# A change to a kernel

A Trainium2 kernel in Tile for eight cores. Each change is traced through the code before it is run; then its result is given, and at the end why.

## The inputs

From the reference program:

~~~python
D_MODEL = 1024
BATCH = 1
SEQ = 256
DEPTH = 2
N_MEM = 256
EPS = 1e-6
NEG = -1e30
NSA_HEAD_DIM = 64
NSA_HEADS = (D_MODEL // 2) // NSA_HEAD_DIM
NSA_KV_GROUPS = 2
NSA_Q_WIDTH = NSA_HEADS * NSA_HEAD_DIM
NSA_KV_WIDTH = NSA_KV_GROUPS * NSA_HEAD_DIM
L_CMP = 32
D_CMP = 16
CMP_HIDDEN = 2 * NSA_HEAD_DIM
L_SLC = 64
N_SLC_SEL = 16
WINDOW = 512
Q_BLOCK = 128
FORCE_BONUS = 1.0e3
SGU_WIDTH = D_MODEL // 4
SGU_GROUPS = 4
SGU_CHUNK = 128
POOL_WIDTH = D_MODEL // 4
POOL_WINDOWS = (2, 4, 8, 16)
N_BRANCH = 3
IN_SPLITS = (NSA_Q_WIDTH, 6 * NSA_KV_WIDTH, 3 * NSA_HEADS, 2 * SGU_WIDTH, POOL_WIDTH, N_BRANCH * D_MODEL)
IN_WIDTH = NSA_Q_WIDTH + 6 * NSA_KV_WIDTH + 3 * NSA_HEADS + 2 * SGU_WIDTH + POOL_WIDTH + N_BRANCH * D_MODEL
XA_HEADS = 4
XA_HEAD_DIM = 128
XA_WIDTH = XA_HEADS * XA_HEAD_DIM
PEER_HEADS = 8
PEER_KEYS = 128
PEER_EXPERTS = PEER_KEYS * PEER_KEYS
PEER_QDIM = 128
PEER_TOPK = 16
PEER_BLOCK = 128
kernel_name = "hybrid_nsa_sgu_pool_peer_block"
~~~

The reference program's inputs, by name, type and shape, before any split over the cores:

~~~text
x: bfloat16 [1, 256, 1024]
mem: bfloat16 [1, 256, 1024]
mix_norm: bfloat16 [2, 1024]
w_in: bfloat16 [2, 1024, 5144]
nsa_q_norm: bfloat16 [2, 64]
nsa_k_norm: bfloat16 [2, 3, 64]
cmp_pe: bfloat16 [2, 2, 32, 64]
cmp_w1: bfloat16 [2, 2, 32, 64, 128]
cmp_w2: bfloat16 [2, 2, 128, 64]
sgu_ln_g: bfloat16 [2, 256]
sgu_ln_b: bfloat16 [2, 256]
sgu_w: bfloat16 [2, 4, 128, 128]
sgu_b: bfloat16 [2, 4, 128]
pool_w: bfloat16 [2, 4, 64, 64]
pool_scale: bfloat16 [2, 256]
lift_a: bfloat16 [2, 512, 1024]
lift_b: bfloat16 [2, 256, 1024]
lift_c: bfloat16 [2, 256, 1024]
w_out: bfloat16 [2, 1024, 1024]
xa_norm: bfloat16 [2, 1024]
mem_norm: bfloat16 [2, 1024]
xa_wq: bfloat16 [2, 1024, 512]
xa_wk: bfloat16 [2, 1024, 512]
xa_wv: bfloat16 [2, 1024, 512]
xa_q_norm: bfloat16 [2, 128]
xa_k_norm: bfloat16 [2, 128]
xa_wo: bfloat16 [2, 512, 1024]
ffn_norm: bfloat16 [2, 1024]
peer_wq: bfloat16 [2, 1024, 1024]
peer_keys1: bfloat16 [2, 128, 64]
peer_keys2: bfloat16 [2, 128, 64]
peer_u: bfloat16 [2, 16384, 1024]
peer_v: bfloat16 [2, 16384, 1024]
~~~

## The kernel

This version passes the check below. Parts that the changes do not touch are left out, as marked.

~~~python
from concourse import bass, mybir
from concourse.kernels.custom_comms.mesh import (
    tile_mesh_allgather_device,
    tile_mesh_alltoall_device,
)
BF = mybir.dt.bfloat16
F16 = mybir.dt.float16
F32 = mybir.dt.float32
U32 = mybir.dt.uint32
A = mybir.ActivationFunctionType
O = mybir.AluOpType
AX = mybir.AxisListType.X
# ... lines 13 to 20 left out
def bc(ap, axis, n):
    ap = ap.unsqueeze(axis)
    shape = list(ap.shape)
    shape[axis] = n
    return ap.to_broadcast(shape)
def kernel(tc, ins, outs):
    nc = tc.nc
    V, S, P, T, Y = nc.vector, nc.scalar, nc.gpsimd, nc.tensor, nc.sync
    pids = {}
    def pid_of(eng):
        if id(eng) not in pids:
            pids[id(eng)] = eng.partition_id()
        return pids[id(eng)]
    with tc.sbuf_pool(name="const", bufs=1) as cp, tc.sbuf_pool(name="wts", bufs=1) as wp, \
            tc.sbuf_pool(name="act", bufs=1) as ap, tc.sbuf_pool(name="wk", bufs=2) as kp, \
            tc.psum_pool(name="ps", bufs=1) as pp:
        def ps(shape, dt=F32, tag="a", bufs=None):
            return pp.tile(shape, dt, name="ps_" + tag, tag=tag, bufs=bufs or {"a": 3, "tr": 2, "s": 3}[tag])
# ... lines 39 to 41 left out
        S.dma_start(out=xn[:, 1, :], in_=xsrc[:, 1, :])
        rowsm = cp.tile([16, 128], BF, name="rowsm")
        S.dma_start(out=rowsm[:], in_=ins["mix_norm"].rearrange("l (k p) -> (l k) p", p=128))
        S.preload_act_table_set(LNEXP)
        W = {}
        def load_win(l):
            big = wp.tile([128, 16384], BF, name="bigA", tag="A32")
            W["bigA"] = big
            w = big[:, 0:11808].rearrange("p (k c) -> p k c", k=8)
            src = ins["w_in"][l].rearrange("(k p) c -> p k c", p=128)
            def ld(eng, o, n, col):
                eng.dma_start(out=w[:, :, o:o + n], in_=src[:, :, bass.ds(col, n)])
# ... lines 54 to 72 stand in the diff
        def load_merge(l):
            w = W["in"]
            r = pid_of(Y)
            src = ins["w_in"][l].rearrange("(k p) c -> p k c", p=128)
            for n in range(3):
                Y.dma_start(out=w[:, :, 1092 + 128 * n:1220 + 128 * n], in_=src[:, :, bass.ds(r * 128 + (2072 + 1024 * n), 128)])
# ... lines 79 to 84 stand in the diff
        P.dma_start(out=rows[64:66, :], in_=ins["xa_q_norm"][:, :])
        P.dma_start(out=rows[66:68, :], in_=ins["xa_k_norm"][:, :])
        S.dma_start(out=rows[68:70, 0:64], in_=ins["nsa_q_norm"][:, :])
        S.dma_start(out=rows[68:70, 64:128], in_=ins["nsa_q_norm"][:, :])
        S.dma_start(out=rows[70:72, :], in_=ins["nsa_k_norm"][:, 1:3, :].rearrange("l a d -> l (a d)"))
        P.dma_start(out=rows[72:74, 0:64], in_=ins["nsa_k_norm"][:, 0, :])
        rq = pid_of(P)
        P.dma_start(out=rows[74:76, 64:128], in_=ins["pool_scale"][:, bass.ds((rq // 2) * 64, 64)])
        for l in range(2):
            for c in range(2):
# ... lines 95 to 105 stand in the diff
        V.memset(mneg[:], 0.0)
        P.affine_select(out=mneg[:], in_=mneg[:], pattern=[[-1, 128]], compare_op=O.is_ge, fill=NEG, base=0, channel_multiplier=1)
        cneg = cp.tile([128, 2, 15], BF, name="cneg")
        V.memset(cneg[:], 0.0)
        P.affine_select(out=cneg[:], in_=cneg[:], pattern=[[128, 2], [-16, 15]], compare_op=O.is_ge, fill=NEG, base=-31, channel_multiplier=1)
        cmask = cp.tile([128, 2, 15], F32, name="cmask")
        V.memset(cmask[:], 1.0)
        P.affine_select(out=cmask[:], in_=cmask[:], pattern=[[128, 2], [-16, 15]], compare_op=O.is_ge, fill=0.0, base=-31, channel_multiplier=1)
        ones = cp.tile([128, 128], F32, name="ones")
        V.memset(ones[:], 1.0)
        onesb = cp.tile([1, 64], BF, name="onesb")
        V.memset(onesb[:], 1.0)
        bones = cp.tile([128, 128], F32, name="bones")
# ... lines 119 to 136 left out
        V.tensor_reduce(out=mblk[:], in_=idf[:].rearrange("p (h t) -> p h t", h=4), axis=AX, op=O.add)
# ... lines 138 to 146 left out
        V.reciprocal(icnt[:], icnt[:])
        def rstd_from(out, in_, n):
            S.activation(out=out, in_=in_, func=A.Ln, bias=eps[0:out.shape[0], 0:1], scale=1.0 / n)
            S.activation(out=out, in_=out, func=A.Exp, scale=-0.5)
        H = ap.tile([128, 8, 2, 256], F16, name="H0", tag="H")
        s0 = wp.tile([128, 4096], F32, name="s0", tag="pq")
# ... lines 153 to 170 stand in the diff
        V.tensor_copy(colsm[:], pt[:])
        onesB = cp.tile([128, 128], BF, name="onesB")
# ... lines 173 to 193 stand in the diff
                              mybir.DependencyInfo(mybir.DependencyClass.NoSync, mybir.DependencyReason.DATA), reason="order")
        def split(hi, lo, src, tmp_src=None):
            V.tensor_copy(hi, src)
            if lo is not None:
                V.tensor_tensor(lo, src, hi, O.subtract)
        def gelu(out, src_ps, shape, tag):
            p, n = shape
            t = kp.tile([128, 320], F32, name="g_t", tag="g_t")[0:p, 0:n]
            S.activation(out=t, in_=src_ps, func=A.Square)
            V.scalar_tensor_tensor(t, t, 1.0 / C_GELU, src_ps, O.add, O.mult)
            V.tensor_scalar(t, t, -25.0 / C_GELU, None, O.max)
            S.activation(out=t, in_=t, func=A.Exp, scale=-S_GELU * C_GELU)
            S.activation(out=t, in_=t, func=A.Ln, bias=one1[0:p, 0:1])
            S.activation(out=t, in_=t, func=A.Exp, scale=-1.0)
            V.tensor_tensor(out, src_ps, t, O.mult)
        def norm_T(x, gain, hi, lo):
            d = F32 if lo is not None else BF
            sq = kp.tile([128, 8, 32], d, name="n_sq", tag="n_sq", bufs=1)
# ... lines 212 to 215 left out
            for k in range(8):
                T.matmul(p[:], lhsT=(ones if lo is not None else onesB)[:], rhs=sq[:, k, :], start=k == 0, stop=k == 7)
            r = kp.tile([128, 32], F32, name="n_r", tag="n_r")
            rstd_from(r[:], p[:], 1024)
            if lo is None:
                V.tensor_tensor(hi, xg[:], bc(r[:], 1, 8), O.mult)
# ... lines 222 to 234 stand in the diff
            for c in range(2):
                w1 = ins["cmp_w1"][l, c]
                for b in range(2):
                    Y.dma_start(out=cw[64 * b:64 * b + 64, c], in_=w1[16 * b:16 * b + 16].rearrange("a d e -> d a e"))
            W["cmp1"] = cw
            c2 = wp.tile([128, 2, 64], BF, name="cmp2", tag="cmp2")
            Y.dma_start(out=c2[:], in_=ins["cmp_w2"][l].rearrange("c e d -> e c d"))
            W["cmp2"] = c2
            sw = wp.tile([128, 128], BF, name="sguw", tag="sguw")
            Y.dma_start(out=sw[:], in_=ins["sgu_w"][l, bass.ds(r // 2, 1), :, :].rearrange("a t s -> (a t) s"))
            W["sguw"] = sw
            sb = wp.tile([1, 128], BF, name="sgub", tag="sgub")
# ... lines 247 to 260 left out
        def load_b(l):
            big = wp.tile([128, 16384], BF, name="bigB", tag="B32")
# ... lines 263 to 269 left out
        def load_c(l):
            t = wp.tile([128, 8, 1024], BF, name="pq", tag="pq")
            Y.dma_start(out=t[:], in_=ins["peer_wq"][l].rearrange("(k p) c -> p k c", p=128))
            W["pq"] = t
            kn = wp.tile([128, 128], BF, name="pkn", tag="pkn")
            Y.dma_start(out=kn[:, 0:64], in_=ins["peer_keys1"][l])
            Y.dma_start(out=kn[:, 64:128], in_=ins["peer_keys2"][l])
            W["pkn"] = kn
# ... lines 278 to 284 left out
        def mem_prep():
            mn = memT["mn"]
            S.activation(out=junk, in_=mn[:], func=A.Square, accum_out=st[:, 2:3])
            rstd_from(st[:, 3:4], st[:, 2:3], 1024)
            mh = s0[:, 3072:4096]
            V.tensor_scalar(mh, mn[:], st[:, 3:4], None, O.mult)
            m = ap.tile([128, 8, 128], F32, name="memT")
            for k in range(0, 8, 2):
                p = ps([128, 256], tag="tr")
                for j in range(2):
                    T.transpose(p[:, j * 128:j * 128 + 128], mh[:, (k + j) * 128:(k + j + 1) * 128], idf[:])
                V.tensor_copy(m[:, k:k + 2, :], p[:].rearrange("p (a b) -> p a b", a=2))
            memT["m"] = m
        def kv_load(l):
            r = pid_of(Y)
            wkv = ap.tile([128, 2, 8, 128], BF, name="wkv", tag="h4" if l else "x4")
            memT[l] = wkv
            for i, nm in enumerate(("xa_wk", "xa_wv")):
                Y.dma_start(out=wkv[:, i], in_=ins[nm][l].rearrange("(k p) c -> p k c", p=128)[:, :, bass.ds((r // 2) * 128, 128)])
        def kv_prep(l):
            np_ = 2 if l == 0 else 1
            DT = F32 if l == 0 else F16
            wkv = memT[l]
            m = memT["m"]
            mh = ap.tile([128, 8, 2, 128], F16, name="mhT", tag="PO")
            for k in range(8):
                V.tensor_scalar(mh[:, k, 0, :], m[:, k, :], col(G_MEM + 8 * l + k), None, O.mult)
                if np_ == 2:
                    V.scalar_tensor_tensor(mh[:, k, 1, :], m[:, k, :], col(G_MEM + 8 * l + k), mh[:, k, 0, :], O.mult, O.subtract)
            pk = ps([128, 128], tag="s")
            pv = ps([128, 128], tag="s")
            n = 8 * np_
            for i in range(n):
                k, j = divmod(i, np_)
                T.matmul(pk[:], lhsT=wkv[:, 0, k, :], rhs=mh[:, k, j, :], start=i == 0, stop=i == n - 1)
            for i in range(n):
                k, j = divmod(i, np_)
                T.matmul(pv[:], lhsT=mh[:, k, j, :], rhs=wkv[:, 1, k, :], start=i == 0, stop=i == n - 1)
            kv = ap.tile([128, 2, 128], DT, name="kvp", tag="kvp")
            V.tensor_copy(kv[:, 1, :], pv[:])
            sq = kp.tile([128, 128], F32, name="kv_sq", tag="kv_sq", bufs=1)
            S.activation(out=sq[:], in_=pk[:], func=A.Square)
            p2 = ps([128, 128], tag="s")
            T.matmul(p2[:], lhsT=ones[:], rhs=sq[:], start=True, stop=True)
            rs = kp.tile([128, 128], F32, name="kv_r", tag="kv_r", bufs=1)
            rstd_from(rs[:], p2[:], 128)
            V.scalar_tensor_tensor(kv[:, 0, :], pk[:], col(66 + l), rs[:], O.mult, O.mult)
            kvr = ap.tile([128, 8, 2, 128], DT, name="kvr", tag="kvr1" if l else "kvr")
            tile_mesh_allgather_device(tc, kvr[:].rearrange("p r a b -> p r (a b)"), kv[:].rearrange("p a b -> p (a b)"),
# ... lines 334 to 343 stand in the diff
                    p = ps([128, 8, 128], BF, tag="tr")
                    for k in range(8):
# ... lines 346 to 352 stand in the diff
            for a in range(0, 16, 4):
                Y.dma_start(out=vt[:, a:a + 4, :], in_=ins["peer_v"][l, a * 128:(a + 4) * 128, :].rearrange("(a p) d -> p a d", p=128))
            UT["vt"] = vt
        def layer(l, H, X, Hr=None):
            np_ = 2 if l == 0 else 1
            DT, ident, SQ, BON, ON = (F32, idf, F32, bones, ones) if l == 0 else (F16, idh, BF, bonesB, onesB)
            w = W["in"]
            rv = pid_of(V)
            def hmm(out, lhsT, hsrc=None):
                n = 8 * np_
                for i in range(n):
                    k, j = divmod(i, np_)
                    if hsrc is None:
                        rhs = H[:, k, j, :] if l == 0 else Hr[:, :, k, :]
                    else:
                        rhs = hsrc[:, k, j, :]
                    T.matmul(out, lhsT=lhsT(k), rhs=rhs, start=i == 0, stop=i == n - 1)
            def hmm_nat(out, hsrc, lo, hi, rhs):
                n = 8 * np_
                for i in range(n):
                    k, j = divmod(i, np_)
                    T.matmul(out, lhsT=hsrc[:, k, j, lo:hi], rhs=rhs(k), start=i == 0, stop=i == n - 1)
            def headnorm(pz, gain, name):
                sq = kp.tile([128, 256], SQ, name="h_sq", tag="h_sq", bufs=1)
                S.activation(out=sq[:], in_=pz[:], func=A.Square)
                p2 = ps([128, 256], tag="s")
                T.matmul(p2[:], lhsT=BON[:], rhs=sq[:], start=True, stop=True)
                r = kp.tile([128, 256], F32, name="h_r", tag="h_r", bufs=1)
                rstd_from(r[:], p2[:], 64)
# ... lines 382 to 399 stand in the diff
                for b in range(2):
                    sl = slice(64 * b, 64 * b + 64)
                    src = raw[sl, 16 * b:16 * b + 240].rearrange("p (n a) -> p a n", a=16)
# ... lines 403 to 499 stand in the diff
            gelu(vg[:], pv[:], (128, 320), "v")
            bs = kp.tile([128, 6], F32, name="bs", tag="bs")
            V.bn_stats(out=bs[:], in_=vg[:, 0:256])
# ... lines 503 to 505 left out
            rstd_from(rl[:], mv[:, 1:2], 1)
            vn = kp.tile([128, 64], F32, name="vn", tag="vn")
            V.tensor_scalar(vn[:], vg[:, 256:320], mv[:, 0:1], rl[:, 0:1], O.subtract, O.mult)
            V.tensor_tensor(vn[:], vn[:], W["sgugb"][:, 0, :], O.mult)
# ... lines 510 to 530 stand in the diff
            wsum = ap.tile([128, 5, 256], F32, name="wsum", tag="scr12")
            V.tensor_copy(wsum[hi, 4, :], pp_[hi, :])
            prev = wsum[:, 4, :]
# ... lines 534 to 540 left out
            ws_ = wsum[hi, bass.ds(rv // 2, 1), :].rearrange("p a b -> p (a b)")
            V.tensor_scalar(dsel[hi], ws_, iwin[hi, bass.ds(rv // 2, 1)], None, O.mult)
            V.tensor_tensor(dsel[hi, 0:16], wsum[hi, bass.ds(rv // 2, 1), 0:16].rearrange("p a b -> p (a b)"),
                            icnt[hi, bass.ds(rv // 2, 1), :].rearrange("p a b -> p (a b)"), O.mult)
# ... lines 545 to 571 stand in the diff
            pl = ps([128, 256], tag="a")
            for r in range(8):
                for j in range(np_):
                    T.matmul(pl[:], lhsT=la[0:64, r, :], rhs=OA[0:64, r, j, 0:256], start=r + j == 0, stop=r == 7 and j == np_ - 1)
            V.tensor_tensor(ms[:], pl[:], G3[:, 0, :], O.mult)
# ... lines 577 to 588 left out
            V.tensor_tensor(mt[:], pl[:], G3[:, 2, :], O.mult)
            V.tensor_tensor(ms[:], ms[:], mt[:], O.add)
            MP = ap.tile([128, 8, np_, 32], F16, name="MP", tag="MP")
            m3 = ms[:].rearrange("p (r t) -> p r t", r=8)
            split(MP[:, :, 0, :], MP[:, :, 1, :] if np_ == 2 else None, m3)
# ... lines 594 to 599 stand in the diff
                for dc in range(8):
                    for i in range(n):
                        k, j = divmod(i, np_)
                        T.matmul(po[:, dc, :], lhsT=wt[:, k, dc * 128:dc * 128 + 128], rhs=src(k, j), start=i == 0, stop=i == n - 1)
                V.tensor_tensor(X[:], X[:], po[:], O.add)
# ... lines 605 to 610 stand in the diff
                for i in range(n):
                    k, j = divmod(i, np_)
                    T.matmul(pq[:, h, :], lhsT=W["xq"][:, k, h * 128:h * 128 + 128], rhs=hx[:, j, k, :], start=i == 0, stop=i == n - 1)
            sq = kp.tile([128, 128], SQ, name="xq_sq", tag="kv_sq", bufs=1)
            S.activation(out=sq[:], in_=pq[:].rearrange("p a b -> p (a b)"), func=A.Square)
            p2 = ps([128, 128], tag="s")
            T.matmul(p2[:], lhsT=ON[:], rhs=sq[:], start=True, stop=True)
            rx = kp.tile([128, 128], F32, name="xq_r", tag="kv_r", bufs=1)
# ... lines 619 to 624 stand in the diff
                for m in range(2):
                    T.matmul(pS[32 * h:32 * h + 32, m * 128:m * 128 + 128], lhsT=xq[:, 32 * h:32 * h + 32], rhs=kvr[:, 2 * h + m, 0, :],
# ... lines 627 to 641 stand in the diff
                    T.matmul(po[:, h, :], lhsT=kvr[:, 2 * h + a, 1, :], rhs=xpt[:, a, h * 32:h * 32 + 32], start=a == 0, stop=a == 1)
# ... lines 643 to 655 stand in the diff
                for i in range(n):
                    k, j = divmod(i, np_)
                    T.matmul(pq[:, h, :], lhsT=W["pq"][:, k, h * 128:h * 128 + 128], rhs=hf[:, j, k, :], start=i == 0, stop=i == n - 1)
            q = kp.tile([128, 256], DT, name="rq", tag="rq", bufs=1)
            V.tensor_copy(q[:], pq[:].rearrange("p a b -> p (a b)"))
            pt = ps([128, 128], BF, tag="tr")
# ... lines 662 to 664 left out
            S12 = ap.tile([128, 2, 2, 128], F32, name="S12", tag="S12")
            for b in range(2):
                p_ = ps([128, 2, 128], tag="s")
                sl = slice(64 * b, 64 * b + 64)
# ... lines 669 to 671 left out
            V12 = kp.tile([128, 2, 2, 16], F32, name="V12", tag="V12")
            I12 = kp.tile([128, 2, 2, 16], U32, name="I12", tag="I12")
            def top16(vals, idxs, data, tmp):
                V.max(out=vals[:, 0:8], in_=data)
                V.max_index(out=idxs[:, 0:8], in_max=vals[:, 0:8], in_values=data)
                V.match_replace(out=tmp, in_to_replace=vals[:, 0:8], in_values=data, imm_value=-3e38)
                V.max(out=vals[:, 8:16], in_=tmp)
# ... lines 679 to 686 stand in the diff
            ci = kp.tile([128, 2, 16], U32, name="ci", tag="ci")
            for hh in range(2):
                cand = kp.tile([128, 16, 16], F32, name="cand", tag="cand", bufs=1)
                V.tensor_tensor(cand[:], bc(V12[:, hh, 0, :], 2, 16), bc(V12[:, hh, 1, :], 1, 16), O.add)
                tmp = kp.tile([128, 256], F32, name="tk2", tag="tk2", bufs=1)
                top16(cv[:, hh], ci[:, hh], cand[:].rearrange("p a b -> p (a b)"), tmp[:])
# ... lines 693 to 716 left out
            for hh in range(2):
                pr = ps([128, 3, 32], tag="s")
                sl = slice(64 * hh, 64 * hh + 64)
# ... lines 720 to 723 left out
            for t4 in range(0, 32, 4):
                pg = ps([128, 4, 128], tag="s")
# ... lines 726 to 735 left out
            ut, vt = UT["ut"], UT["vt"]
# ... lines 737 to 757 left out
            for dc in range(8):
                pv = ps([128, 256], tag="a")
# ... lines 760 to 771 left out
            V.tensor_tensor(X[:], X[:], pf[:].rearrange("p (k t) -> p k t", k=8), O.add)
        load_a(0)
        load_merge(0)
        mem_load()
        kv_load(0)
        load_b(0)
        load_c(0)
        layer(0, H, X)
        hm = kp.tile([128, 8, 32], F16, name="hm", tag="hm", bufs=1)
        norm_T(X[:], colsm[:, 8:16], hm[:], None, )
        H1r = ap.tile([128, 8, 8, 32], F16, name="H1r", tag="PO")
        tile_mesh_allgather_device(tc, H1r[:].rearrange("p r k t -> p r (k t)"), hm[:].rearrange("p k t -> p (k t)"),
                                   "R p f -> S p R f", replica_groups=GROUPS)
        H1 = ap.tile([128, 8, 1, 256], F16, name="H1", tag="H")
# ... lines 786 to 797 left out
        big = wp.tile([128, 16384], BF, name="bigY", tag="A32")
# ... lines 799 to 801 left out
~~~

## The check

Each version is built for the chip and then run in the instruction-level simulator with its race detector on. The run must end, and the outputs must be finite and agree with the reference within bounds. A version can fail by a data race, a semaphore race, a deadlock, NaN or inf, wrong values, a read of memory that it has not written, or a refusal by the build. The simulator fills memory that was never written with NaN and refuses most reads of bytes that still belong to an earlier tile. Tile gives a tile its slot at its first write; tiles of one tag take their slots in the order in which the code first writes them, while other ready work may be reordered; a deadlock over slots is found when the kernel is built.

## Change 1, to the kernel above

~~~diff
--- before.py
+++ after.py
@@ -54,19 +54,19 @@
             r = pid_of(Y)
             g, q2 = r // 4, r // 2
             ld(Y, 0, 64, r * 64)
-            V.tensor_copy(w[:, :, 64:128], w[:, :, 0:64])
+            P.tensor_copy(w[:, :, 64:128], w[:, :, 0:64])
             ld(Y, 384, 64, g * 64 + (512 + 256))
             ld(Y, 448, 64, g * 64 + (512 + 512))
             ld(Y, 128, 64, g * 64 + 512)
-            V.tensor_copy(w[:, :, 192:256], w[:, :, 128:192])
+            P.tensor_copy(w[:, :, 192:256], w[:, :, 128:192])
             ld(Y, 256, 64, g * 64 + (512 + 128))
-            V.tensor_copy(w[:, :, 320:384], w[:, :, 256:320])
+            P.tensor_copy(w[:, :, 320:384], w[:, :, 256:320])
             ld(Y, 512, 64, g * 64 + (512 + 384))
             ld(Y, 576, 64, g * 64 + (512 + 640))
             ld(Y, 640, 3, r * 3 + 1280)
             ld(Y, 644, 256, 1304 + 256)
-            rv = pid_of(V)
-            V.tensor_copy(w[:, :, 900:964], w[:, :, bass.ds((rv // 2) * 64 + 644, 64)])
+            rp = pid_of(P)
+            P.tensor_copy(w[:, :, 900:964], w[:, :, bass.ds((rp // 2) * 64 + 644, 64)])
             ld(Y, 964, 64, q2 * 64 + 1304)
             ld(Y, 1028, 64, q2 * 64 + 1816)
             W["in"] = w
@@ -79,6 +79,11 @@
         load_win(0)
         rows = cp.tile([128, 128], BF, name="rows")
         rows2 = cp.tile([64, 128], BF, name="rows2")
+        idf = cp.tile([128, 128], F32, name="idf")
+        P.memset(idf[:], 1.0)
+        P.affine_select(out=idf[:], in_=idf[:], pattern=[[-1, 128]], compare_op=O.is_equal, fill=0.0, base=0, channel_multiplier=1)
+        idb = cp.tile([128, 128], BF, name="idb")
+        V.tensor_copy(idb[:], idf[:])
         V.memset(rows[:], 0.0)
         for i, nm in ((1, "xa_norm"), (2, "mem_norm"), (3, "ffn_norm")):
             P.dma_start(out=rows[16 * i:16 * i + 16, :], in_=ins[nm].rearrange("l (k p) -> (l k) p", p=128))
@@ -95,11 +100,6 @@
                 i = (l * 2 + c) * 16
                 P.dma_start(out=rows2[i:i + 16, :].rearrange("a (b d) -> a b d", b=2),
                             in_=ins["cmp_pe"][l, c].rearrange("(b a) d -> a b d", b=2))
-        idf = cp.tile([128, 128], F32, name="idf")
-        V.memset(idf[:], 1.0)
-        P.affine_select(out=idf[:], in_=idf[:], pattern=[[-1, 128]], compare_op=O.is_equal, fill=0.0, base=0, channel_multiplier=1)
-        idb = cp.tile([128, 128], BF, name="idb")
-        V.tensor_copy(idb[:], idf[:])
         idh = cp.tile([128, 128], F16, name="idh")
         V.tensor_copy(idh[:], idf[:])
         mneg = cp.tile([128, 128], BF, name="mneg")
@@ -153,18 +153,21 @@
         hn = s0[:, 0:2048].rearrange("p (a d) -> p a d", a=2)
         st = cp.tile([128, 4], F32, name="st")
         junk = s0[:, 2048:3072]
-        def x0_stage():
+        def x0_stage(after):
             for a in range(2):
                 S.activation(out=junk, in_=xn[:, a, :], func=A.Square, accum_out=st[:, a:a + 1])
             rstd_from(st[:, 0:2], st[:, 0:2], 1024)
             for a in range(2):
                 V.tensor_scalar(hn[:, a, :], xn[:, a, :], st[:, a:a + 1], None, O.mult)
-            for k in range(8):
-                p = ps([128, 256], tag="tr")
-                for a in range(2):
-                    T.transpose(p[:, a * 128:a * 128 + 128], hn[:, a, k * 128:k * 128 + 128], idf[:])
-                S.activation(out=H[:, k, 0, :], in_=p[:], func=A.Copy, scale=colsm[:, k:k + 1])
-                V.scalar_tensor_tensor(H[:, k, 1, :], p[:], colsm[:, k:k + 1], H[:, k, 0, :], O.mult, O.subtract)
+            for k in range(10):
+                if k < 8:
+                    p = ps([128, 256], tag="tr" if k % 2 else "s")
+                    for a in range(2):
+                        T.transpose(p[:, a * 128:a * 128 + 128], hn[:, a, k * 128:k * 128 + 128], idf[:])
+                    S.activation(out=H[:, k, 0, :], in_=p[:], func=A.Copy, scale=colsm[:, k:k + 1])
+                    V.scalar_tensor_tensor(H[:, k, 1, :], p[:], colsm[:, k:k + 1], H[:, k, 0, :], O.mult, O.subtract)
+                if k >= 2:
+                    after(k - 2)
         colsm = cp.tile([128, 16], F32, name="colsm")
         pt = ps([128, 16], BF, tag="tr")
         T.transpose(pt[:], rowsm[:], idb[0:16, 0:16])
@@ -173,21 +176,29 @@
         P.tensor_copy(onesB[:], ones[:])
         bonesB = cp.tile([128, 128], BF, name="bonesB")
         P.tensor_copy(bonesB[:], bones[:])
-        x0_stage()
         cols = cp.tile([128, 128], F32, name="cols")
         cols2 = cp.tile([128, 64], F32, name="cols2")
-        pt = ps([128, 128], BF, tag="tr")
-        T.transpose(pt[:], rows[:], idb[:])
-        V.tensor_copy(cols[:], pt[:])
-        pt = ps([128, 64], BF, tag="tr")
-        T.transpose(pt[:], rows2[:], idb[0:64, 0:64])
-        V.tensor_copy(cols2[:], pt[:])
+        qg = cp.tile([128, 4], F32, name="qg")
         G_MIX, G_XA, G_MEM, G_FFN = 0, 16, 32, 48
         def col(i):
             return cols[:, i:i + 1]
-        qg = cp.tile([128, 4], F32, name="qg")
-        V.tensor_scalar(qg[:, 0:2], cols[:, 68:70], 0.125, None, O.mult)
-        V.tensor_scalar(qg[:, 2:4], cols[:, 64:66], 128 ** -0.5, None, O.mult)
+        xo = ap.tile([32, 1024], BF, name="xo")
+        P.dma_start(out=xo[:], in_=ins["x"][0, bass.ds(rq * 32, 32), :])
+        X = ap.tile([128, 8, 32], F32, name="X")
+        def late_cols():
+            pt = ps([128, 128], BF, tag="tr")
+            T.transpose(pt[:], rows[:], idb[:])
+            V.tensor_copy(cols[:], pt[:])
+            pt = ps([128, 64], BF, tag="tr")
+            T.transpose(pt[:], rows2[:], idb[0:64, 0:64])
+            V.tensor_copy(cols2[:], pt[:])
+            V.tensor_scalar(qg[:, 0:2], cols[:, 68:70], 0.125, None, O.mult)
+            V.tensor_scalar(qg[:, 2:4], cols[:, 64:66], 128 ** -0.5, None, O.mult)
+        def x_own():
+            p = ps([128, 8, 32], BF, tag="tr")
+            for k in range(8):
+                T.transpose(p[:, k, :], xo[:, k * 128:k * 128 + 128], idb[0:32, 0:32])
+            V.tensor_copy(X[:], p[:])
         pre = {}
         def pin(ins_, after):
             tc.add_manual_dep(ins_.ins, after.ins.name,
@@ -222,13 +233,6 @@
             else:
                 V.tensor_tensor(xg[:], xg[:], bc(r[:], 1, 8), O.mult)
                 split(hi, lo, xg[:])
-        xo = ap.tile([32, 1024], BF, name="xo")
-        P.dma_start(out=xo[:], in_=ins["x"][0, bass.ds(rq * 32, 32), :])
-        X = ap.tile([128, 8, 32], F32, name="X")
-        p = ps([128, 8, 32], BF, tag="tr")
-        for k in range(8):
-            T.transpose(p[:, k, :], xo[:, k * 128:k * 128 + 128], idb[0:32, 0:32])
-        V.tensor_copy(X[:], p[:])
         def load_a(l):
             r = pid_of(Y)
             cw = W["bigA"][:, 12288:16384].rearrange("p (c a e) -> p c a e", c=2, a=16)
@@ -334,10 +338,12 @@
                                        "R p f -> S p R f", replica_groups=GROUPS)
             KVR[l] = kvr
         UT = {}
-        def load_u(l):
+        def u_alloc(l):
             big = wp.tile([128, 16384], BF, name="bigU", tag="A32")
-            ut = big[:].rearrange("p (a k e) -> p a k e", a=16, k=8)
-            for a in range(0, 16, 2):
+            UT["ut"] = big[:].rearrange("p (a k e) -> p a k e", a=16, k=8)
+        def u_block(l, b):
+            ut = UT["ut"]
+            for a in range(2 * b, 2 * b + 2, 2):
                 un = kp.tile([128, 2, 1024], BF, name="un", tag="un", bufs=2)
                 Y.dma_start(out=un[:], in_=ins["peer_u"][l, a * 128:(a + 2) * 128, :].rearrange("(a p) d -> p a d", p=128))
                 for j in range(2):
@@ -346,7 +352,6 @@
                         T.transpose(p[:, k, :], un[:, j, k * 128:(k + 1) * 128], idb[:])
                     V.tensor_copy(ut[:, a + j, 0:4], p[:, 0:4])
                     S.activation(out=ut[:, a + j, 4:8], in_=p[:, 4:8], func=A.Copy)
-            UT["ut"] = ut
         def load_v(l):
             big = wp.tile([128, 16384], BF, name="bigV", tag="B32")
             vt = big[:].rearrange("p (a d) -> p a d", a=16)
@@ -382,18 +387,40 @@
                 o = ap.tile([128, 256], DT, name=name, tag=name)
                 V.scalar_tensor_tensor(o[:], pz[:], gain, r[:], O.mult, O.mult)
                 return o
+            ms_ = tc.manual_schedule(engines={mybir.EngineType.PE})
+            ms_.__enter__()
             pq = ps([128, 256], tag="a")
-            hmm(pq[:], lambda k: w[:, k, 0:128])
+            pk = ps([128, 256], tag="a")
+            prs = [ps([128, 256], tag="a"), ps([128, 256], tag="s")]
+            def first(k):
+                for t, o in ((pq, 0), (pk, 384), (prs[0], 128), (prs[1], 256)):
+                    for j in range(np_):
+                        T.matmul(t[:], lhsT=w[:, k, o:o + 128], rhs=H[:, k, j, :] if l == 0 else Hr[:, :, k, :],
+                                 start=k + j == 0, stop=k == 7 and j == np_ - 1)
+            if l == 0:
+                x0_stage(first)
+                late_cols()
+            else:
+                for k in range(8):
+                    first(k)
+            OP = ap.tile([128, np_, 384], F16, name="OP", tag="OP")
+            P.memset(OP[64:128, :, 256:384], 0.0)
+            Hc = ap.tile([128, 8, np_, 128], F16, name="Hc", tag="h4")
+            V.tensor_copy(Hc[:], H[:, :, 0:np_, bass.ds((rv % 2) * 128, 128)])
+            vsw = ap.tile([128, 2, 2, 64], DT, name="vsw", tag="vsw")
+            gat = ap.tile([128, 2, 3], F32, name="gat", tag="gat")
+            def nat_v(a):
+                pv = ps([128, 131], tag="a")
+                hmm_nat(pv[:], H, a * 128, a * 128 + 128, lambda k: w[:, k, 512:643])
+                V.tensor_copy(vsw[:, a], pv[:, 0:128].rearrange("p (a b) -> p a b", a=2))
+                V.tensor_scalar(gat[:, a, :], pv[:, 128:131], -80.0, None, O.max)
+            nat_v(0)
             qn = headnorm(pq, qg[:, l:l + 1], "qn")
-            pk = ps([128, 256], tag="a")
-            hmm(pk[:], lambda k: w[:, k, 384:512])
             kn = headnorm(pk, col(70 + l), "kn")
             Xc = []
             for c in range(2):
-                pr = ps([128, 256], tag="a")
-                hmm(pr[:], lambda k: w[:, k, 128 + 128 * c:256 + 128 * c])
                 raw = kp.tile([128, 256], F32, name="raw", tag="raw", bufs=1)
-                S.activation(out=raw[:], in_=pr[:], func=A.Copy)
+                S.activation(out=raw[:], in_=prs[c][:], func=A.Copy)
                 xc = ap.tile([128, np_, 16, 15], F16, name=f"xc{c}", tag=f"xc{c}")
                 xf = kp.tile([128, 16, 15], F32, name="xf", tag="xf", bufs=1)
                 pe = cols2[:, (l * 2 + c) * 16:(l * 2 + c) * 16 + 16]
@@ -403,97 +430,10 @@
                     V.tensor_tensor(xf[sl], src, bc(pe[sl], 2, 15), O.add)
                 split(xc[:, 0], xc[:, 1] if np_ == 2 else None, xf[:])
                 Xc.append(xc)
-            vsw = ap.tile([128, 2, 2, 64], DT, name="vsw", tag="vsw")
-            gat = ap.tile([128, 2, 3], F32, name="gat", tag="gat")
-            for a in range(2):
-                pv = ps([128, 131], tag="a")
-                hmm_nat(pv[:], H, a * 128, a * 128 + 128, lambda k: w[:, k, 512:643])
-                V.tensor_copy(vsw[:, a], pv[:, 0:128].rearrange("p (a b) -> p a b", a=2))
-                V.tensor_scalar(gat[:, a, :], pv[:, 128:131], -80.0, None, O.max)
+            nat_v(1)
             S.activation(out=gat[:], in_=gat[:], func=A.Exp, scale=-1.0)
             V.tensor_scalar(gat[:], gat[:], 1.0, None, O.add)
             V.reciprocal(gat[:], gat[:])
-            Hc = ap.tile([128, 8, np_, 128], F16, name="Hc", tag="h4")
-            V.tensor_copy(Hc[:], H[:, :, 0:np_, bass.ds((rv % 2) * 128, 128)])
-            hid = []
-            for c in range(2):
-                ph = ps([128, 15], tag="s")
-                n = 16 * np_
-                for i in range(n):
-                    a, j = divmod(i, np_)
-                    T.matmul(ph[:], lhsT=W["cmp1"][:, c, a, :], rhs=Xc[c][:, j, a, :], start=i == 0, stop=i == n - 1)
-                hg = kp.tile([128, 15], F32, name="hg", tag="hg")
-                gelu(hg[:], ph[:], (128, 15), "c")
-                hd = kp.tile([128, 2, 15], F16, name="hd", tag=f"hd{c}")
-                split(hd[:, 0], hd[:, 1] if np_ == 2 else None, hg[:])
-                hid.append(hd)
-            pc = ps([64, 15], tag="s")
-            for j in range(np_):
-                T.matmul(pc[:], lhsT=W["cmp2"][:, 0, :], rhs=hid[0][:, j, :], start=j == 0, stop=j == np_ - 1)
-            pvc = ps([15, 64], tag="s")
-            for j in range(np_):
-                T.matmul(pvc[:], lhsT=hid[1][:, j, :], rhs=W["cmp2"][:, 1, :], start=j == 0, stop=j == np_ - 1)
-            vc = kp.tile([15, 64], DT, name="vc", tag="vc", bufs=1)
-            V.tensor_copy(vc[:], pvc[:])
-            sq = kp.tile([64, 15], F32, name="c_sq", tag="c_sq")
-            S.activation(out=sq[:], in_=pc[:], func=A.Square)
-            p2 = ps([64, 15], tag="s")
-            T.matmul(p2[:], lhsT=bones[0:64, 0:64], rhs=sq[:], start=True, stop=True)
-            rc = kp.tile([64, 15], F32, name="c_r", tag="c_r")
-            rstd_from(rc[:], p2[:], 64)
-            kc = kp.tile([64, 15], DT, name="kc", tag="kc")
-            V.scalar_tensor_tensor(kc[:], pc[:], cols[0:64, 72 + l:73 + l], rc[:], O.mult, O.mult)
-            PT = [ap.tile([128, 384], DT, name=f"pt{b}", tag=f"pt{b}") for b in range(2)]
-            for b in range(2):
-                sl = slice(64 * b, 64 * b + 64)
-                pt = ps([128, 384], DT, tag="tr")
-                for a in range(2):
-                    nk = 128 * (a + 1)
-                    pS = ps([128, 256], tag="s")
-                    T.matmul(pS[:, 0:nk], lhsT=qn[sl, a * 128:a * 128 + 128], rhs=kn[sl, 0:nk], start=True, stop=False)
-                    T.matmul(pS[:, a * 128:nk], lhsT=idb[:], rhs=mneg[:], start=False, stop=True)
-                    m = kp.tile([128, 3], F32, name="sm", tag="sm", bufs=4)
-                    V.tensor_reduce(out=m[:, 0:1], in_=pS[:, 0:nk], axis=AX, op=O.max, negate=True)
-                    pe_ = kp.tile([128, 256], DT, name="pe_", tag="pe_", bufs=2)
-                    S.activation(out=pe_[:, 0:nk], in_=pS[:, 0:nk], func=A.Exp, bias=m[:, 0:1], accum_out=m[:, 1:2])
-                    V.reciprocal(m[:, 2:3], m[:, 1:2])
-                    V.tensor_scalar(pe_[:, 0:nk], pe_[:, 0:nk], m[:, 2:3], gat[:, a, 1 + b:2 + b], O.mult, O.mult)
-                    for k in range(a + 1):
-                        o = (k * 256 + a * 128) if k == 0 else 256
-                        T.transpose(pt[:, o:o + 128], pe_[:, k * 128:k * 128 + 128], ident[:])
-                if b == 0:
-                    S.activation(out=PT[b][:], in_=pt[:], func=A.Copy)
-                else:
-                    V.tensor_copy(PT[b][:], pt[:])
-            pcs = ps([128, 2, 15], tag="s")
-            for a in range(2):
-                T.matmul(pcs[:, a, :], lhsT=qn[0:64, a * 128:a * 128 + 128], rhs=kc[:], start=True, stop=False)
-                T.matmul(pcs[:, a, :], lhsT=idb[:], rhs=cneg[:, a, :], start=False, stop=True)
-            mc = kp.tile([128, 2], F32, name="mc", tag="mc")
-            V.tensor_reduce(out=mc[:], in_=pcs[:], axis=AX, op=O.max)
-            ce = kp.tile([128, 2, 15], F32, name="ce", tag="ce")
-            V.tensor_tensor(ce[:], pcs[:], bc(mc[:], 2, 15), O.subtract)
-            S.activation(out=ce[:], in_=ce[:], func=A.Exp)
-            V.tensor_tensor(ce[:], ce[:], cmask[:], O.mult)
-            V.tensor_reduce(out=mc[:], in_=ce[:], axis=AX, op=O.add)
-            V.tensor_scalar(mc[:], mc[:], 1e-30, None, O.max)
-            V.reciprocal(mc[:], mc[:])
-            V.tensor_tensor(mc[:], mc[:], gat[:, :, 0], O.mult)
-            cw_ = kp.tile([128, 2, 15], DT, name="cw_", tag="cw_")
-            V.tensor_tensor(cw_[:], ce[:], bc(mc[:], 2, 15), O.mult)
-            ptc = ps([15, 256], DT, tag="tr")
-            for a in range(2):
-                T.transpose(ptc[:, a * 128:a * 128 + 128], cw_[:, a, :], ident[:])
-            PTc = kp.tile([15, 256], DT, name="PTc", tag="PTc", bufs=1)
-            V.tensor_copy(PTc[:], ptc[:])
-            po = ps([64, 256], tag="a")
-            T.matmul(po[:], lhsT=vc[:], rhs=PTc[:], start=True, stop=False)
-            for b in range(2):
-                T.matmul(po[:], lhsT=vsw[:, 0, b, :], rhs=PT[b][:, 0:256], start=False, stop=False)
-                T.matmul(po[:, 128:256], lhsT=vsw[:, 1, b, :], rhs=PT[b][:, 256:384], start=False, stop=b == 1)
-            OP = ap.tile([128, np_, 384], F16, name="OP", tag="OP")
-            P.memset(OP[64:128, :, 256:384], 0.0)
-            split(OP[0:64, 0, 0:256], OP[0:64, 1, 0:256] if np_ == 2 else None, po[:])
             pv = ps([128, 320], tag="a")
             hmm_nat(pv[:], Hc, 0, 128, lambda k: w[:, k, 644:964])
             vg = ap.tile([128, 320], F32, name="vg", tag="vg")
@@ -510,21 +450,59 @@
             V.tensor_tensor(vn[:], vn[:], W["sgugb"][:, 1, :], O.add)
             vh = kp.tile([128, 2, 64], F16, name="vh", tag="vh")
             split(vh[:, 0], vh[:, 1] if np_ == 2 else None, vn[:])
-            pt = ps([128, 128], BF, tag="tr")
-            T.transpose(pt[:], W["sguw"][:], idb[:])
-            swT = kp.tile([128, 128], BF, name="swT", tag="swT", bufs=1)
-            V.tensor_copy(swT[:], pt[:])
-            P.affine_select(out=swT[:], in_=swT[:], pattern=[[1, 128]], compare_op=O.is_ge, fill=0.0, base=0, channel_multiplier=-1)
-            pm = ps([64, 128], tag="s")
-            T.matmul(pm[:], lhsT=onesb[:], rhs=W["sgub"][:], start=True, stop=False)
-            for j in range(np_):
-                T.matmul(pm[:], lhsT=vh[:, j, :], rhs=swT[:], start=False, stop=j == np_ - 1)
+            hid = []
+            for c in range(2):
+                ph = ps([128, 15], tag="s")
+                n = 16 * np_
+                for i in range(n):
+                    a, j = divmod(i, np_)
+                    T.matmul(ph[:], lhsT=W["cmp1"][:, c, a, :], rhs=Xc[c][:, j, a, :], start=i == 0, stop=i == n - 1)
+                hg = kp.tile([128, 15], F32, name="hg", tag="hg")
+                gelu(hg[:], ph[:], (128, 15), "c")
+                hd = kp.tile([128, 2, 15], F16, name="hd", tag=f"hd{c}")
+                split(hd[:, 0], hd[:, 1] if np_ == 2 else None, hg[:])
+                hid.append(hd)
+            PT = [ap.tile([128, 384], DT, name=f"pt{b}", tag=f"pt{b}") for b in range(2)]
+            PE_ = {}
+            def score(b, a):
+                sl = slice(64 * b, 64 * b + 64)
+                nk = 128 * (a + 1)
+                pS = ps([128, 256], tag="s")
+                T.matmul(pS[:, 0:nk], lhsT=qn[sl, a * 128:a * 128 + 128], rhs=kn[sl, 0:nk], start=True, stop=False)
+                T.matmul(pS[:, a * 128:nk], lhsT=idb[:], rhs=mneg[:], start=False, stop=True)
+                m = kp.tile([128, 3], F32, name="sm", tag="sm", bufs=4)
+                V.tensor_reduce(out=m[:, 0:1], in_=pS[:, 0:nk], axis=AX, op=O.max, negate=True)
+                pe_ = kp.tile([128, 256], DT, name="pe_", tag="pe_", bufs=3)
+                S.activation(out=pe_[:, 0:nk], in_=pS[:, 0:nk], func=A.Exp, bias=m[:, 0:1], accum_out=m[:, 1:2])
+                V.reciprocal(m[:, 2:3], m[:, 1:2])
+                V.tensor_scalar(pe_[:, 0:nk], pe_[:, 0:nk], m[:, 2:3], gat[:, a, 1 + b:2 + b], O.mult, O.mult)
+                PE_[b, a] = pe_
+            def trans(b):
+                pt = ps([128, 384], DT, tag="tr")
+                for a in range(2):
+                    for k in range(a + 1):
+                        o = a * 128 if k == 0 else 256
+                        T.transpose(pt[:, o:o + 128], PE_[b, a][:, k * 128:k * 128 + 128], ident[:])
+                if b == 0:
+                    S.activation(out=PT[b][:], in_=pt[:], func=A.Copy)
+                else:
+                    V.tensor_copy(PT[b][:], pt[:])
+            score(0, 0)
+            score(0, 1)
+            score(1, 0)
+            score(1, 1)
             pu = ps([64, 128], tag="a")
             hmm(pu[:], lambda k: w[:, k, 964:1028], Hc)
             ug = kp.tile([64, 128], F32, name="ug", tag="ug", bufs=1)
             gelu(ug[:], pu[:], (64, 128), "u")
-            V.tensor_tensor(ug[:], ug[:], pm[:], O.mult)
-            split(OP[0:64, 0, 256:384], OP[0:64, 1, 256:384] if np_ == 2 else None, ug[:])
+            pc = ps([64, 15], tag="s")
+            for j in range(np_):
+                T.matmul(pc[:], lhsT=W["cmp2"][:, 0, :], rhs=hid[0][:, j, :], start=j == 0, stop=j == np_ - 1)
+            pvc = ps([15, 64], tag="s")
+            for j in range(np_):
+                T.matmul(pvc[:], lhsT=hid[1][:, j, :], rhs=W["cmp2"][:, 1, :], start=j == 0, stop=j == np_ - 1)
+            vc = kp.tile([15, 64], DT, name="vc", tag="vc", bufs=1)
+            V.tensor_copy(vc[:], pvc[:])
             pp_ = ps([128, 256], tag="a")
             hmm(pp_[64:128, :], lambda k: w[:, k, 1028:1092])
             hi = slice(64, 128)
@@ -545,27 +523,82 @@
             V.tensor_tensor(dsel[hi], dsel[hi], wsum[hi, 4, :], O.subtract)
             dh = kp.tile([128, 2, 256], F16, name="dh", tag="dh", bufs=1)
             split(dh[hi, 0], dh[hi, 1] if np_ == 2 else None, dsel[hi])
+            sq = kp.tile([64, 15], F32, name="c_sq", tag="c_sq")
+            S.activation(out=sq[:], in_=pc[:], func=A.Square)
+            p2 = ps([64, 15], tag="s")
+            T.matmul(p2[:], lhsT=bones[0:64, 0:64], rhs=sq[:], start=True, stop=True)
+            rc = kp.tile([64, 15], F32, name="c_r", tag="c_r")
+            rstd_from(rc[:], p2[:], 64)
+            kc = kp.tile([64, 15], DT, name="kc", tag="kc")
+            V.scalar_tensor_tensor(kc[:], pc[:], cols[0:64, 72 + l:73 + l], rc[:], O.mult, O.mult)
+            trans(0)
+            pt = ps([128, 128], BF, tag="tr")
+            T.transpose(pt[:], W["sguw"][:], idb[:])
+            swT = kp.tile([128, 128], BF, name="swT", tag="swT", bufs=1)
+            V.tensor_copy(swT[:], pt[:])
+            P.affine_select(out=swT[:], in_=swT[:], pattern=[[1, 128]], compare_op=O.is_ge, fill=0.0, base=0, channel_multiplier=-1)
+            pcs = ps([128, 2, 15], tag="s")
+            for a in range(2):
+                T.matmul(pcs[:, a, :], lhsT=qn[0:64, a * 128:a * 128 + 128], rhs=kc[:], start=True, stop=False)
+                T.matmul(pcs[:, a, :], lhsT=idb[:], rhs=cneg[:, a, :], start=False, stop=True)
+            mc = kp.tile([128, 2], F32, name="mc", tag="mc")
+            V.tensor_reduce(out=mc[:], in_=pcs[:], axis=AX, op=O.max)
+            ce = kp.tile([128, 2, 15], F32, name="ce", tag="ce")
+            V.tensor_tensor(ce[:], pcs[:], bc(mc[:], 2, 15), O.subtract)
+            S.activation(out=ce[:], in_=ce[:], func=A.Exp)
+            V.tensor_tensor(ce[:], ce[:], cmask[:], O.mult)
+            V.tensor_reduce(out=mc[:], in_=ce[:], axis=AX, op=O.add)
+            V.tensor_scalar(mc[:], mc[:], 1e-30, None, O.max)
+            V.reciprocal(mc[:], mc[:])
+            V.tensor_tensor(mc[:], mc[:], gat[:, :, 0], O.mult)
+            cw_ = kp.tile([128, 2, 15], DT, name="cw_", tag="cw_")
+            V.tensor_tensor(cw_[:], ce[:], bc(mc[:], 2, 15), O.mult)
+            G3 = ap.tile([128, 3, 256], F32, name="G3", tag="G3")
+            def gate(n):
+                pg = ps([128, 256], tag="a")
+                hmm(pg[:], lambda k: w[:, k, 1092 + 128 * n:1220 + 128 * n])
+                V.tensor_scalar(G3[:, n, :], pg[:], -40.0, None, O.max)
+            gate(0)
+            trans(1)
+            pm = ps([64, 128], tag="s")
+            T.matmul(pm[:], lhsT=onesb[:], rhs=W["sgub"][:], start=True, stop=False)
+            for j in range(np_):
+                T.matmul(pm[:], lhsT=vh[:, j, :], rhs=swT[:], start=False, stop=j == np_ - 1)
+            V.tensor_tensor(ug[:], ug[:], pm[:], O.mult)
+            split(OP[0:64, 0, 256:384], OP[0:64, 1, 256:384] if np_ == 2 else None, ug[:])
+            ptc = ps([15, 256], DT, tag="tr")
+            for a in range(2):
+                T.transpose(ptc[:, a * 128:a * 128 + 128], cw_[:, a, :], ident[:])
+            PTc = kp.tile([15, 256], DT, name="PTc", tag="PTc", bufs=1)
+            V.tensor_copy(PTc[:], ptc[:])
+            if l == 0:
+                x_own()
+                mem_prep()
+            gate(1)
             py = ps([128, 256], tag="s")
             for j in range(np_):
                 T.matmul(py[hi], lhsT=W["poolw"][hi, :], rhs=dh[hi, j, :], start=j == 0, stop=j == np_ - 1)
             V.tensor_scalar(dsel[hi], py[hi], cols[hi, 74 + l:75 + l], None, O.mult)
             split(OP[hi, 0, 0:256], OP[hi, 1, 0:256] if np_ == 2 else None, dsel[hi])
+            po = ps([64, 256], tag="a")
+            T.matmul(po[:], lhsT=vc[:], rhs=PTc[:], start=True, stop=False)
+            for b in range(2):
+                T.matmul(po[:], lhsT=vsw[:, 0, b, :], rhs=PT[b][:, 0:256], start=False, stop=False)
+                T.matmul(po[:, 128:256], lhsT=vsw[:, 1, b, :], rhs=PT[b][:, 256:384], start=False, stop=b == 1)
+            split(OP[0:64, 0, 0:256], OP[0:64, 1, 0:256] if np_ == 2 else None, po[:])
             OA = ap.tile([128, 8, np_, 384], F16, name="OA", tag="scr12")
             tile_mesh_allgather_device(tc, OA[:].rearrange("p r j f -> p r (j f)"), OP[:].rearrange("p j f -> p (j f)"),
                                        "R p f -> S p R f", replica_groups=GROUPS)
-            if l == 0:
-                kv_load(1)
-                mem_prep()
-                kv_prep(0)
-                kv_prep(1)
-            G3 = ap.tile([128, 3, 256], F32, name="G3", tag="G3")
-            for n in range(3):
-                pg = ps([128, 256], tag="a")
-                hmm(pg[:], lambda k: w[:, k, 1092 + 128 * n:1220 + 128 * n])
-                V.tensor_scalar(G3[:, n, :], pg[:], -40.0, None, O.max)
+            gate(2)
             S.activation(out=G3[:], in_=G3[:], func=A.Exp, scale=-1.0)
             S.activation(out=G3[:], in_=G3[:], func=A.Ln, bias=one1[:, 0:1])
             S.activation(out=G3[:], in_=G3[:], func=A.Exp, scale=-1.0)
+            if l == 0:
+                kv_prep(0)
+                kv_load(1)
+            u_alloc(l)
+            u_block(l, 0)
+            u_block(l, 1)
             la = W["lift"]
             ms = kp.tile([128, 256], F32, name="ms", tag="ms", bufs=1)
             mt = kp.tile([128, 256], F32, name="mt", tag="mt", bufs=1)
@@ -594,6 +627,9 @@
             MR = ap.tile([128, 8, np_, 32], F16, name="MR", tag="MR")
             tile_mesh_alltoall_device(tc, MR[:].rearrange("p r j t -> p r (j t)"), MP[:].rearrange("p r j t -> p r (j t)"),
                                       replica_groups=GROUPS)
+            u_block(l, 2)
+            if l == 0:
+                kv_prep(1)
             def proj(wt, nk, src):
                 po = ps([128, 8, 32], tag="s")
                 n = nk * np_
@@ -605,6 +641,7 @@
             proj(W["wo"], 8, lambda k, j: MR[:, k, j, :])
             hx = kp.tile([128, 2, 8, 32], F16, name="hx", tag="hx", bufs=1)
             norm_T(X[:], cols[:, G_XA + 8 * l:G_XA + 8 * l + 8], hx[:, 0], hx[:, 1] if np_ == 2 else None)
+            u_block(l, 3)
             pq = ps([128, 4, 32], tag="s")
             n = 8 * np_
             for h in range(4):
@@ -619,6 +656,7 @@
             rstd_from(rx[:], p2[:], 128)
             xq = kp.tile([128, 128], DT, name="xqn", tag="xqn", bufs=1)
             V.scalar_tensor_tensor(xq[:], pq[:].rearrange("p a b -> p (a b)"), qg[:, 2 + l:3 + l], rx[:], O.mult, O.mult)
+            u_block(l, 4)
             kvr = KVR[l]
             pS = ps([128, 256], tag="s")
             for h in range(4):
@@ -627,15 +665,17 @@
                              start=True, stop=True)
             m = kp.tile([128, 3], F32, name="xm", tag="sm", bufs=4)
             V.tensor_reduce(out=m[:, 0:1], in_=pS[:], axis=AX, op=O.max, negate=True)
-            pe_ = kp.tile([128, 256], DT, name="xpe", tag="pe_", bufs=2)
+            pe_ = kp.tile([128, 256], DT, name="xpe", tag="pe_", bufs=3)
             S.activation(out=pe_[:], in_=pS[:], func=A.Exp, bias=m[:, 0:1], accum_out=m[:, 1:2])
             V.reciprocal(m[:, 2:3], m[:, 1:2])
             V.tensor_scalar(pe_[:], pe_[:], m[:, 2:3], None, O.mult)
+            u_block(l, 5)
             pt = ps([128, 2, 128], DT, tag="tr")
             for a in range(2):
                 T.transpose(pt[:, a, :], pe_[:, a * 128:a * 128 + 128], ident[:])
             xpt = kp.tile([128, 2, 128], DT, name="xpt", tag="xpt", bufs=1)
             V.tensor_copy(xpt[:], pt[:])
+            u_block(l, 6)
             po = ps([128, 4, 32], tag="s")
             for h in range(4):
                 for a in range(2):
@@ -643,13 +683,14 @@
             xoh = kp.tile([128, 2, 4, 32], F16, name="xoh", tag="xoh", bufs=1)
             split(xoh[:, 0], xoh[:, 1] if np_ == 2 else None, po[:])
             proj(W["xo"], 4, lambda k, j: xoh[:, j, k, :])
-            load_u(l)
             load_v(l)
             hf = kp.tile([128, 2, 8, 32], F16, name="hf", tag="hf", bufs=1)
             norm_T(X[:], cols[:, G_FFN + 8 * l:G_FFN + 8 * l + 8], hf[:, 0], hf[:, 1] if np_ == 2 else None)
             HF = ap.tile([128, 8, 8, 32], F16, name="HF", tag="h4")
             tile_mesh_allgather_device(tc, HF[:].rearrange("p r k t -> p r (k t)"), hf[:, 0].rearrange("p k t -> p (k t)"),
                                        "R p f -> S p R f", replica_groups=GROUPS)
+            u_block(l, 7)
+            ms_.__exit__(None, None, None)
             pq = ps([128, 8, 32], tag="s")
             n = 8 * np_
             for h in range(8):
@@ -679,8 +720,8 @@
                 V.max_index(out=idxs[:, 8:16], in_max=vals[:, 8:16], in_values=tmp)
             for hh in range(2):
                 for b in range(2):
-                    tmp = kp.tile([128, 128], F32, name="tk", tag="tk", bufs=1)
-                    top16(V12[:, hh, b], I12[:, hh, b], S12[:, hh, b, :], tmp[:])
+                    tmp = kp.tile([128, 256], F32, name="tk", tag="tk2", bufs=1)[:, 0:128]
+                    top16(V12[:, hh, b], I12[:, hh, b], S12[:, hh, b, :], tmp)
             I12f = kp.tile([128, 2, 2, 16], F32, name="I12f", tag="I12f")
             V.tensor_copy(I12f[:], I12[:])
             cv = kp.tile([128, 2, 16], F32, name="cv", tag="cv")
~~~

### Trace

1. The hunks in order.
- `load_win`: four column duplications in bigA (tag A32) move from Vector to GpSimd; `rv` becomes `rp`.
- `idf`, `idb` are made earlier; the memset moves to GpSimd.
- `x0_stage(after)`: PSUM tiles alternate between tags "s" and "tr"; a callback runs two trips late. It writes `junk` and `hn`, both parts of `s0` (tag "pq").
- The call `x0_stage()` at kernel level goes; `late_cols` and `x_own` become functions.
- `load_u` splits into `u_alloc` and `u_block` (tags A32, "un", "tr").
- `layer`: a manual schedule on PE; `first` fills three "a" tiles and one "s" tile together; nat_v, scores, transposes, gates and the u blocks are interleaved; `pe_` goes to bufs=3.
- `mem_prep`, `kv_prep` and `kv_load(1)` are re-placed; "tk" joins "tk2".

2. GpSimd copies in `load_win`. Source and destination are SBUF, so the ban on GpSimd in PSUM is not touched. `rp = pid_of(P)` is a value on the same engine that uses it. `rv` in `layer` is made by its own `rv = pid_of(V)`, so the removed name leaves no gap.

3. Names read after the moves. `idb` is written before `T.transpose(pt[:], rowsm[:], idb[0:16, 0:16])`. `cols`, `cols2` and `qg` are written in `late_cols`, called in layer 0 before `headnorm(pq, qg[:, l:l + 1], "qn")`. `X` is written in `x_own`, before `proj` reads it. `rq` is set before the moved `xo` DMA. These close on those lines.

4. The PSUM count in `first`. Layer 0, trip k=0: "s" tile; k=1: "tr"; k=2: "s", then `first(0)` first-writes pq, pk, prs[0] (all three "a" slots) and prs[1] (one "s"). Trips k=4 and k=6 use the other two "s" slots, each freed by the Scalar and Vector reads into H. Trips 8 and 9 only call `first(6)` and `first(7)`. Flags: start at k=0, j=0, stop at k=7, j=np_-1, and each of the four groups has a bank of its own, so no group's start clears another's bits.

5. Can `nat_v(0)` get an "a" slot? PE order places it before the headnorm matmuls. pq and pk are held until `V.scalar_tensor_tensor(o[:], pz[:], gain, r[:], O.mult, O.mult)`, which needs a later PE matmul. prs[0], however, is last read by `S.activation(out=raw[:], in_=prs[c][:], func=A.Copy)`, which needs no further PE work, and only PE is named in the manual schedule. That copy can run first and give its slot. No cycle here.

6. Scores. `pe_` has three slots, four tiles before `trans(0)`. The fourth waits for PE_[0,0], released in `trans(0)`. Its pS keeps one "s" slot meanwhile; pc takes the second, pvc the third, and pvc is freed by `V.tensor_copy(vc[:], pvc[:])` before p2 needs it. `kc` then frees pc and p2. PE reaches `trans(0)`, which needs only the first two `pe_` tiles. This fits, with no slack.

7. bigU in A32. It waits for bigA. The w view spans 8 × 1476 = 11808 columns and cmp1 12288 to 16384; the last printed reader of w is `gate(2)`, just before `u_alloc(l)`. The 480 columns between could not hold the lift (at least 8 × 128 = 1024 columns), which is read later. Where `W["lift"]` is loaded is left out; it does not fit beside these two in bigA.

8. Now `s0`, made by `s0 = wp.tile([128, 4096], F32, name="s0", tag="pq")`. Pool `wp` has bufs=1: one slot for tag "pq", 4096 × 4 = 16384 bytes per partition. `load_c` makes `t = wp.tile([128, 8, 1024], BF, name="pq", tag="pq")`, 8 × 1024 × 2 = 16384 bytes, the same single slot. Which is written first? The tile() call for s0 comes first, but the slot goes at the first write.

9. Before the change, the kernel-level `x0_stage()` wrote `junk` and `hn` long before `load_c(0)`. So s0 held the slot first, and the DMA into t waited until s0's last accessor, in `mem_prep`. That call lies later in the code, but needs nothing from t.

10. After the change, what writes s0 before `load_c(0)`? The hunk from `hn = s0[...]` to the `colsm` transpose is wholly printed: it only makes views and defines the function. The following hunk removes `x0_stage()` and adds no write of s0. The remaining user is `mem_prep`, now called inside `layer`. Could the left-out `mem_load` write s0? Columns 0:2048 are `hn`, 2048:3072 `junk`, 3072:4096 `mh`, and `mn` comes through `memT["mn"]`; no printed line suggests it.

11. The tail of the kernel is unchanged: `load_c(0)` and then `layer(0, H, X)`. Code order of first writes on tag "pq" is therefore t (`Y.dma_start(out=t[:], in_=ins["peer_wq"][l]...)`) and then s0 (`S.activation(out=junk, in_=xn[:, a, :], func=A.Square, ...)` in `x0_stage(first)`).

12. Can t be released without s0? t is read by `T.matmul(pq[:, h, :], lhsT=W["pq"][:, k, ...], rhs=hf[:, j, k, :], ...)` late in layer 0. `hf` comes from norm_T of X, which took the projections, which came from OP and G3, which came from H, and H is the transpose of `hn` in s0. So s0 waits for t's release, t's release waits for the query matmul, and that matmul waits for s0. Freedom to reorder ready work does not help, because the order of first writes within a tag is fixed. The cycle does not depend on timing.

13. The rest, briefly. `kv_load(1)` takes tag h4 after Hc; its reader `kv_prep(1)` precedes HF, which also takes h4. `tk` as a slice of a 256-wide "tk2" tile has the width that `top16` needs. `mem_prep` before the OA gather and `kv_prep(0)` after it read a memT["m"] that is already written. None is worse than step 12.

14. Weighing: the only certain fault is the reversed first-write order on the one-slot tag "pq". It is met when slots are assigned, before any simulation, so the forecast is a deadlock over slots found by the build. The remaining doubt is a hidden early write of s0 in `mem_load`.

Verdict before the run: it deadlocks (chance of passing: 7 in 100).

### Result

The version deadlocked.

~~~text
concourse.bass_interp.DeadlockException: Deadlock detected!
Tile OP_2443 (needed by I-2444, InstMemset from kernel.py::407) is waiting for a slot of tag 'OP' (without tag= or offset=, a tile's tag is its name) of pool 'act' (bufs=1); all of that tag's slots are held by OP_391.
Tile wkv_253 (needed by I-254, InstDMACopy from kernel.py::307) is waiting for a slot of tag 'x4' of pool 'act' (bufs=1); all of that tag's slots are held by xn_109.
Tile s0_213 (needed by I-273, InstActivation from kernel.py::158) is waiting for a slot of tag 'pq' of pool 'wts' (bufs=1); all of that tag's slots are held by pq_260.
Tile un_1052 (needed by I-1053, InstDMACopy from kernel.py::348) is waiting for a slot of tag 'un' (without tag= or offset=, a tile's tag is its name) of pool 'wk' (bufs=2); all of that tag's slots are held by un_944, un_968.
Tile bigV_1538 (needed by I-1539, InstDMACopy from kernel.py::359) is waiting for a slot of tag 'B32' of pool 'wts' (bufs=1); all of that tag's slots are held by bigB_256.
Tile cmp2_2170 (needed by I-2171, InstDMACopy from kernel.py::245) is waiting for a slot of tag 'cmp2' (without tag= or offset=, a tile's tag is its name) of pool 'wts' (bufs=1); all of that tag's slots are held by cmp2_233.
Tile pkn_2355 (needed by I-2356, InstDMACopy from kernel.py::279) is waiting for a slot of tag 'pkn' (without tag= or offset=, a tile's tag is its name) of pool 'wts' (bufs=1); all of that tag's slots are held by pkn_262.
If the tiles on a line above must be live at the same time, raise bufs= for their tag or give some of them another tag.
Core 0, ins I-255, InstDMACopy from kernel.py::307 deadlocked waiting for instruction I-254, InstDMACopy from kernel.py::307 to start in instruction I-255
Core 0, ins I-274, InstActivation from kernel.py::158 deadlocked waiting for instruction I-273, InstActivation from kernel.py::158 to complete in instruction I-274
[cut]
~~~

## Trying a fix

Steps 8 to 12 found it: s0_213, wanted by I-273 at kernel.py::158, waits for tag 'pq' (bufs=1), held by pq_260. The cut message's other waits do not alter that. `load_c(0)` can follow s0's last use, `mem_prep()`; a separate tag would cost 16384 bytes per partition.

~~~diff
--- before.py
+++ after.py
@@ -575,4 +575,5 @@
                 x_own()
                 mem_prep()
+                load_c(0)
             gate(1)
             py = ps([128, 256], tag="s")
@@ -817,5 +818,4 @@
         kv_load(0)
         load_b(0)
-        load_c(0)
         layer(0, H, X)
         hm = kp.tile([128, 8, 32], F16, name="hm", tag="hm", bufs=1)
~~~

s0 is now written first, and t waits only for the `mh` transposes, which need nothing from `load_c(0)`. wkv_253 can follow once `x0_stage` has read xn_109. No tile grows. The risks are a left-out tag of `mn` that the earlier G3 write now meets, the moved collectives, and the tight count of `pe_` and 's' slots, which the first deadlock may have hidden. The printed counts close, so passing is more likely than not. Chance of passing: 72 in 100.

The patched version passed the check.

The run confirms that the slot cycle is gone and that no further fault shows in the check; the patched version was not run on a chip. The patch cures the fault, and the interleaving stays. The `load_c(0)` loads now stand later in the code, but the peer_wq load had to wait for `s0` before the change too. "s0's last use" holds for the printed lines. The forecast's tag for `mn` was a guess at left-out lines.

## Why change 1 failed

The deciding rule is Tile's, as stated under the check: a slot is given at the first write, and one tag's first writes keep code order. Before the change the kernel-level `x0_stage()` protected these lines, because it wrote `s0` before `load_c(0)`.

The build stops while the instructions are being ordered, so no program exists and nothing reaches a chip.

The trace in hindsight. The trace's forecast was right. Step 11 decided it by setting the two first writes in code order, and step 12 closed the cycle. Two side clauses are false, and neither touches the verdict. Step 13 has `mem_prep` read `memT["m"]`, but `mem_prep` writes it and `kv_prep(0)` reads it. Step 6 has `kc` free p2, whose last reader is the first activation of `rstd_from(rc[:], p2[:], 64)`; `kc` frees only pc. Step 10 rested on the left-out `mem_load`; the message settles that doubt, since the write for which `s0` needs its slot is an activation, with another from the same line, matching the two `junk` activations of `x0_stage`. The patched version keeps the PSUM and `pe_` arrangements of steps 4 to 6, so it builds with them. Step 13's moves of `kv_load(1)` and `mem_prep` stand there too.

To carry over. When a stage is moved into a later function, check every tag its tiles share: if other tiles of that tag are now written first and fill all its slots, and none of them can be released without work that depends on the moved stage, the slots deadlock. With one slot, a single such tile is enough.
